# A change to a kernel

A Trainium2 kernel in raw Bass. Each change is traced through the code before it is run; then its result is given, and at the end why.

## The inputs

From the reference program:

~~~python
D_MODEL = 1024
BATCH = 1
SEQ = 512
DEPTH = 1
N_META = 16
CHUNK = 64
PAD_FRONT = (-N_META) % CHUNK
CONV_W = 4
RMS_EPS = 1e-6
L2_EPS = 1e-6
LB_FLOOR = 1e-30
A_HEADS = 4
A_DK = 128
A_DV = 128
B_HEADS = 4
B_DK = 128
B_DV = 128
C_HEADS = 4
C_DK = 64
C_DV = 128
C_GK_RANK = 16
C_GK_NORM = 16.0
BRANCH_W = 512
N_BRANCH = 3
N_GROUPS = 4
EXP_PER_GROUP = 8
EXPERT_HIDDEN = 256
TOP_K = 2
IN_SPLITS = (
    A_HEADS * A_DK,
    A_HEADS * A_DK,
    A_HEADS * A_DV,
    A_HEADS * A_DV,
    B_HEADS * (2 * B_DK + B_DV),
    B_HEADS,
    B_HEADS,
    B_HEADS * B_DV,
    C_HEADS * C_DK,
    C_HEADS * C_DK,
    C_HEADS * C_DV,
    C_GK_RANK,
    C_HEADS * C_DV,
    N_BRANCH * D_MODEL,
)
IN_COLS = sum(IN_SPLITS)
kernel_name = "hybrid_hgrn2_gdn_gla_hmoe"
~~~

The reference program's inputs, by name, type and shape:

~~~text
x: float32 [1, 512, 1024]
meta_tokens: float32 [16, 1024]
norm_mix: float32 [1, 1024]
w_in: float32 [1, 1024, 8728]
hgrn_lb_logits: float32 [1, 512]
hgrn_norm: float32 [1, 128]
gdn_conv: float32 [1, 4, 1536]
gdn_a_log: float32 [1, 4]
gdn_dt_bias: float32 [1, 4]
gdn_norm: float32 [1, 128]
gla_gk_w2: float32 [1, 16, 256]
gla_gk_b: float32 [1, 256]
gla_norm: float32 [1, 128]
w_branch: float32 [1, 3, 512, 1024]
w_out: float32 [1, 1024, 1024]
norm_ffn: float32 [1, 1024]
router_group_w: float32 [1, 1024, 4]
router_group_b: float32 [1, 4]
router_expert_w: float32 [1, 1024, 32]
router_expert_b: float32 [1, 32]
expert_w_gate: float32 [1, 4, 8, 1024, 256]
expert_w_up: float32 [1, 4, 8, 1024, 256]
expert_w_down: float32 [1, 4, 8, 256, 1024]
norm_final: float32 [1024]
~~~

## The kernel

This version passes the check below. Parts that the changes do not touch are left out, as marked.

~~~python
import numpy as np
import concourse.bass as bass
from concourse import mybir
from contextlib import ExitStack
F32 = mybir.dt.float32
I32 = mybir.dt.int32
ALU = mybir.AluOpType
ACT = mybir.ActivationFunctionType
AX = mybir.AxisListType
P = 128
D = 1024
KD = D // P
# ... lines 13 to 15 left out
LEVELS = 7
PADTOK = P + SEQ
NTP = NT + 1
NB, BW = 3, 512
NG, NE, HID = 4, 8, 256
NX = NG * NE
SLOTS = 64
# ... lines 23 to 30 left out
R_NORM, R_LB, R_AN, R_BN, R_CN, R_CONV, R_GKB, R_FFN = 0, 8, 12, 13, 14, 15, 63, 65
NROWS = R_FFN + KD
QUARTER = P // 4
K_ID, K_SEL = 0, P
K_INC = K_SEL + QUARTER
K_STR, K_UP, K_LOW = K_INC + P, K_INC + 2 * P, K_INC + (2 + LEVELS) * P
# ... lines 37 to 44 left out
def constants():
# ... lines 46 to 51 left out
    for l in range(LEVELS):
        up = ((s ^ t) >> l == 1) & (s < t)
# ... lines 54 to 65 left out
    def __init__(self, sem, names, base=0):
        self.sem, self.names, self.at, self.base = sem, names, 0, base
        self.index = {n: k + 1 for k, n in enumerate(names)}
        assert len(self.index) == len(names)
    def after(self, name, i=0):
# ... lines 71 to 75 left out
    def did(self, name):
        assert self.names[self.at % len(self.names)] == name, (name, self.names[self.at % len(self.names)])
        self.at += 1
        return self.sem, 1
def hybrid_trunk(nc, x, meta_tokens, norm_mix, w_in, hgrn_lb_logits, hgrn_norm, gdn_conv, gdn_a_log,
# ... lines 81 to 84 left out
    with ctx:
# ... lines 86 to 88 left out
        def sem(name):
            if name not in sems:
                sems[name] = ctx.enter_context(nc.semaphore(name))
            return sems[name]
        C = sb("C", [P, KCOLS])
        ident, inc, strict = C[:, K_ID:K_ID + P], C[:, K_INC:K_INC + P], C[:, K_STR:K_STR + P]
        reset = C[:, K_RESET:K_RESET + TOK]
        def up(l):
            return C[:, K_UP + l * P:K_UP + (l + 1) * P]
# ... lines 98 to 108 left out
        gates = sb("gates", [P, NB * KD, SEQ])
        yT = sb("yT", [P, NB * BW // P, SEQ])
        ARENA = 29684
# ... lines 112 to 114 left out
        KH, TH = KD // 2, SEQ // 2
# ... lines 116 to 118 left out
        ring = arena[:, o:o + RING * KD * P].rearrange("p (s k c) -> p s k c", s=RING, k=KD)
# ... lines 120 to 122 left out
        WORK = o
# ... lines 124 to 131 left out
        def bank(n, w=512):
            return ps[:, n * 512:n * 512 + w]
# ... lines 134 to 180 left out
        def setup_late_loads(sp):
            sp.dma_start(C[:, K_INC:], consts[:, K_INC:]).then_inc(sem("consts_loaded"), 16)
            sp.dma_start(bcol[:, 0:4], gdn_a_log[0:1, :].broadcast_to([P, 4])).then_inc(sem("small_loaded"), 16)
            sp.dma_start(bcol[:, 4:8], gdn_dt_bias[0:1, :].broadcast_to([P, 4])).then_inc(sem("small_loaded"), 16)
# ... lines 185 to 191 left out
        def setup_vector(v):
            def square(name, src, r, out_):
                v.tensor_tensor_reduce(scr[0:r], src, src, 1.0, 0.0, ALU.mult, ALU.add, accum_out=out_).then_inc(*dve0.did(name))
            def diagonal(i):
                v.wait_ge(*act0.after(f"rs{i}"))
                v.tensor_scalar(diag[:, i * P:(i + 1) * P], ident, ssq[:, i:i + 1], None, ALU.mult).then_inc(*dve0.did(f"d{i}"))
# ... lines 198 to 213 left out
            v.tensor_scalar(dmeta, ident[0:META, 0:META], ssq[0:META, 4:5], None, ALU.mult).then_inc(*dve0.did("dm"))
# ... lines 215 to 255 left out
        def setup_scalar(a):
# ... lines 257 to 260 left out
            def root(i, r, square):
                a.wait_ge(*square)
                a.activation(r, r, ACT.Ln, bias=eps_c[0:r.shape[0]], scale=1.0 / D).then_inc(*act0.did(f"ln{i}"))
# ... lines 264 to 282 left out
        def setup_tensor(t):
# ... lines 284 to 291 left out
            for i in range(NT):
# ... lines 293 to 299 left out
                if i == 0:
                    t.wait_ge(sem("rows_loaded"), 16 * 8)
                    t.transpose(bank(6, NROWS), rowsb, ident[0:NROWS, 0:NROWS]).then_inc(*pe0.did("rows"))
# ... lines 303 to 309 left out
        A_R, B_R, C_R, CH = 4, 4, 2, 2
# ... lines 311 to 346 left out
        def upper_parts(stage, r):
            at = running_bank(stage, r) * 512 + TH
# ... lines 349 to 351 left out
        def gate_rows(stage, r):
            row = {"a": 0, "b": KD, "c": 2 * KD}[stage] + 2 * r
# ... lines 354 to 376 left out
        class Order:
            def __init__(self, name, names):
                self.sem, self.names, self.at = sem(name), names, 0
# ... lines 380 to 383 left out
            def did(self, name):
                assert self.names[self.at] == name, (name, self.names[self.at])
                self.at += 1
                return self.sem, 1
# ... lines 388 to 514 left out
        HP = P // 2
# ... lines 516 to 527 left out
        def mixers_sync(sp):
            for n, (stage, seg, r) in enumerate(blocks):
# ... lines 530 to 533 left out
                if stage == "m":
                    src = bv[:, 0:KD, r * P:(r + 1) * P] if seg == "ab" else bv[:, KD + r % 2 * 2:KD + r % 2 * 2 + 2, r // 2 * 512:(r // 2 + 1) * 512]
                else:
                    at = block_columns(stage, seg, r)
                    src = wv[:, :, at:at + P]
# ... lines 539 to 541 left out
                sp.dma_start(dst, src).then_inc(sem(f"block_loaded{n % RING}"), 16)
        def mixers_gpsimd(g):
# ... lines 544 to 574 left out
            for r in range(B_R):
                g.wait_ge(*(b_pe.after(f"o.{r - 1}") if r else a_pe.after(f"o.{A_R - 1}")))
                g.dma_start(t5(b_gr), rv[0, r].unsqueeze(0).broadcast_to([P, NTP, P])).then_inc(sem("decay_rows"), 16)
                g.dma_start(t5(b_br), rv[1, r].unsqueeze(0).broadcast_to([P, NTP, P])).then_inc(sem("beta_rows"), 16)
            for r in range(C_R):
                mix_weights("g", r)
        def mixers_tensor(t):
# ... lines 582 to 590 left out
            def wait_for_bank(stage, seg, r):
# ... lines 592 to 628 left out
                else:
                    t.wait_ge(*c_dve.after(f"y_{CH - 1}.{C_R - 1}"))
# ... lines 631 to 756 left out
            def block_products(n, lhs, rhs, l):
                for c in range(first_tile(l), NTP):
                    lo, hi = (slice(c * P + h * HP, c * P + (h + 1) * HP) for h in range(2))
                    at = slice(c * HP, (c + 1) * HP)
# ... lines 761 to 825 left out
            for r in range(A_R):
# ... lines 827 to 838 left out
                if r == 2:
# ... lines 840 to 842 left out
                    t.transpose(bank(7)[0:20, P:2 * P], q_beta, ident).then_inc(*pe0.did("gbrow"))
# ... lines 844 to 882 left out
            for r in range(B_R):
# ... lines 884 to 899 left out
                t.wait_ge(*b_dve.after(f"U.{r}"))
# ... lines 901 to 912 left out
                for l in LB:
                    t.wait_ge(*b_dve.after(f"Db.{r}" if l == 1 else f"D{l - 1}.{r}"))
# ... lines 915 to 1044 left out
        def mixers_scalar(a):
# ... lines 1046 to 1103 left out
            def softplus(q, names, r, out_, src):
                na, ne, nl = (f"{n}.{r}" for n in names)
                a.activation(out_, src, ACT.Abs).then_inc(*q.did(na))
# ... lines 1107 to 1198 left out
            for r in range(B_R):
# ... lines 1200 to 1239 left out
                def half_way(l):
                    a.wait_ge(*b_pe.after(f"Z{l}.{r}"))
                    dst, src = (by_half(b_z, l), half_banks(4, l)) if l < LEVELS - 1 else (by_half(b_z, l)[0:HP, 1], half_banks(4, l)[0:HP, 0])
                    a.activation(dst, src, ACT.Copy).then_inc(*b_act.did(f"Z{l}.{r}"))
# ... lines 1244 to 1312 left out
        def mixers_vector(v):
            def tt(q, name, out_, a_, b2, op=ALU.mult):
                v.tensor_tensor(out_, a_, b2, op).then_inc(*q.did(name))
            def pick(q, name, pm, l, src):
                v.tensor_copy(next_spare(), one_c)
                v.copy_predicated(tiles(pm), over(up(l).bitcast(I32), NT), tiles(src)).then_inc(*q.did(name))
# ... lines 1319 to 1358 left out
            def c_finish(r):
                for s in range(CH):
                    v.wait_ge(*c_act.after(f"ri_{s}.{r}"))
                    v.scalar_tensor_tensor(c_zz[s], bank(6 + s), rowsT[:, R_CN:R_CN + 1], c_ee[s], ALU.mult, ALU.mult
                                           ).then_inc(*c_dve.did(f"y1_{s}.{r}"))
                    v.wait_ge(*c_dve.after(f"y1_{s}.{r}"))
                    tt(c_dve, f"y_{s}.{r}", yT[:, 8 + 2 * r + s, :], c_zz[s], c_g[s])
# ... lines 1366 to 1393 left out
            def second_sum(stage, r):
                p, row = pair_no(stage, r), pair_rows(stage, r)[0]
                v.wait_ge(*pair_pe.after(f"P6.{p}"))
                v.wait_ge(*pair_copy.after(f"P1.{p}"))
                v.tensor_tensor(row[:, TH:], running(stage, r), row[:, 0:TH], ALU.add).then_inc(*pair_sum.did(f"U2.{p}"))
            def upper_sums(stage, r):
                p = pair_no(stage, r)
                row, below = pair_rows(stage, r)
# ... lines 1402 to 1407 left out
                v.tensor_tensor(below[:, TH:], running(stage, r), row[:, TH:], ALU.add).then_inc(*pair_sum.did(f"U3.{p}"))
                v.wait_ge(*pair_sum.after(f"U3.{p}"))
                v.tensor_tensor(row, upper_parts(stage, r), row, ALU.add).then_inc(*pair_sum.did(f"upper.{p}"))
            def lower_sums(stage, r):
                p = pair_no(stage, r)
                above, row = pair_rows(stage, r)
# ... lines 1414 to 1416 left out
                v.tensor_tensor(tiles(row, 2), tiles(lower_parts(stage, r), 2), over(row[:, TH:], 2), ALU.add).then_inc(*pair_sum.did(f"lower.{p}"))
# ... lines 1418 to 1430 left out
            def merged_last(n):
                row, sum_ = gates[:, 2 * KD + n, :], gates[:, n, :]
# ... lines 1433 to 1449 left out
                v.scalar_tensor_tensor(q_dec, q_dec, 0.0, q_la, ALU.max, ALU.add).then_inc(*dve0.did("sp"))
# ... lines 1451 to 1550 left out
            def convolve(s, c, src, r, steps=range(4)):
                n = "qkv".index(s)
                v.wait_ge(*block_done("b", s, r))
                for j in steps:
                    at = R_CONV + (3 - j) * 12 + n * 4 + r
                    wc = rowsT[:, at:at + 1]
                    if j == 0:
                        v.tensor_scalar(c, src, wc, None, ALU.mult).then_inc(*b_dve.did(f"{s}0.{r}"))
                    else:
                        v.wait_ge(*b_dve.after(f"{s}{j - 1}.{r}"))
                        v.scalar_tensor_tensor(c[:, j:], src[:, 0:TOK - j], wc, c[:, j:], ALU.mult, ALU.add).then_inc(*b_dve.did(f"{s}{j}.{r}"))
            def less(s, out_, src, sp, r):
                v.wait_ge(*b_act.after(f"l{s}.{r}"))
                v.scalar_tensor_tensor(out_, src, 0.0, sp, ALU.min, ALU.subtract).then_inc(*b_dve.did(f"t{s}.{r}"))
# ... lines 1565 to 1568 left out
            def padding():
                at = WORK + 8 * PADTOK
# ... lines 1571 to 1575 left out
            for r in range(B_R):
# ... lines 1577 to 1622 left out
                v.wait_ge(*b_dve.after(f"U.{r}"))
# ... lines 1624 to 1647 left out
                for l in LB:
                    v.wait_ge(*b_pe.after(f"EZ{l}.{r}"))
                    if l < LEVELS - 1:
                        v.tensor_copy(next_spare(), one_c)
                        v.copy_predicated(by_half(b_e, l), half_mask(up(l), l), half_banks(6, l)).then_inc(*b_dve.did(f"E{l}.{r}"))
                        v.wait_ge(*b_pe.after(f"ZD{l}.{r}"))
                        v.tensor_copy(next_spare(), one_c)
                        v.copy_predicated(by_half(b_d, l), half_mask(low(l), l), half_banks(4, l)).then_inc(*b_dve.did(f"D{l}.{r}"))
# ... lines 1656 to 1674 left out
                for c in range(NTP):
# ... lines 1676 to 1678 left out
                    if c < NT:
                        v.wait_ge(*b_pe.after(f"S{c}.{r}"))
                        src = bank(7)[:, c % 2 * P:(c % 2 + 1) * P]
                        if c == 0:
                            v.tensor_copy(b_s[:, cs], src).then_inc(*b_dve.did(f"S0.{r}"))
# ... lines 1684 to 1693 left out
            for r in range(C_R):
# ... lines 1695 to 1717 left out
                for l in LV:
# ... lines 1719 to 1721 left out
                    if l == 0:
                        for s in range(CH):
                            v.wait_ge(*c_pe.after(f"gd_{s}.{r}"))
                            tt(c_dve, f"Pd_{s}.{r}", tiles(c_pm[s]), tiles(gram_bank(s)), over(ident, NT))
# ... lines 1726 to 1748 left out
                for s in range(CH):
                    v.wait_ge(*c_pe.after(f"gr{LEVELS - 1}_{s}.{r}"))
# ... lines 1751 to 1758 stand in the diff
            v.tensor_tensor(mixed_wo[:, 0], wo_hi[:, 0:KH], wo_lo[:, 0:KH], ALU.subtract).then_inc(*out_mix.did("T1"))
            v.wait_ge(*out_mix.after("T1"))
# ... lines 1761 to 1765 left out
            for p in range(2):
                row = [[gates[:, i * KH:(i + 1) * KH, (2 * p + j) * P:(2 * p + j + 1) * P] for i in range(2)] for j in range(2)]
                s1, s2, s3, s4 = (mixed_rows[p][:, n] for n in range(4))
                v.tensor_tensor(s1, row[1][0], row[1][1], ALU.add).then_inc(*out_mix.did(f"S1.{p}"))
                v.wait_ge(*out_mix.after(f"S1.{p}"))
                v.tensor_tensor(s2, s1, row[0][0], ALU.subtract).then_inc(*out_mix.did(f"S2.{p}"))
                v.wait_ge(*out_mix.after(f"S2.{p}"))
                v.tensor_tensor(s4, row[0][1], s2, ALU.subtract).then_inc(*out_mix.did(f"S4.{p}"))
                v.tensor_tensor(s3, row[0][0], row[1][0], ALU.subtract).then_inc(*out_mix.did(f"S3.{p}"))
# ... lines 1775 to 1778 left out
        def tail():
            mixers_done = [c_dve.after(f"y_{CH - 1}.{C_R - 1}"), c_pe.after(f"ss_{CH - 1}.{C_R - 1}")]
# ... lines 1781 to 1787 left out
            nfin = gates[:, 22:24, :].rearrange("p a t -> p (a t)")
            pe2 = Steps(sem("router_pe"), ["P1.0", "P1.1", "P2.0", "P2.1", "P5.0", "P6.0", "P3.0", "P7.0", "T0", "P4.0", "P5.1", "T1",
# ... lines 1790 to 1792 left out
            place = ["rk", "pos", "sl0", "sl1", "vi", "xe", "xo", "yi"]
# ... lines 1794 to 1798 left out
            dve2 = Steps(sem("router_dve"), rows_order + choose + place + share + [n for part in more for n in part])
# ... lines 1800 to 1802 left out
            at = [0]
            def small(*shape):
                n = int(np.prod(shape))
                at[0] += n
                assert at[0] <= 900
                ap = rw[:, at[0] - n:at[0]]
# ... lines 1809 to 1814 left out
            first_part = [gates[:, 8, :], arena[:, 2 * 3 * 2 * D:2 * 3 * 2 * D + 512]]
            both_parts = gates[:, 17, :]
            last_rows = mixed_rows[1][:, 0]
            def sync(sp):
                for q in mixers_done:
                    sp.wait_ge(*q)
                for n, half in enumerate((wo_lo, wo_hi)):
                    sp.dma_start(half, w_out[0][:, n * 512:(n + 1) * 512].rearrange("(k p) d -> p k d", p=P)).then_inc(sem("out_w"), 16)
                sp.wait_ge(sem("block_done"), where["m", "ab", KD - 1] + 1)
                sp.dma_start(h, x[0].rearrange("(i p) d -> p i d", p=P)).then_inc(sem("x_again"), 16)
                load_weights(sp, 0, 0)
# ... lines 1826 to 1832 stand in the diff
                sp.dma_start(rb[:, NG:], router_expert_b[0:1, :].broadcast_to([P, NX])).then_inc(sem("tail_small"), 16)
            def scalar(a):
# ... lines 1835 to 1838 left out
                for i in range(NT):
# ... lines 1840 to 1845 left out
                    a.activation(r, r, ACT.Ln, bias=eps_c, scale=1.0 / D).then_inc(*act2.did(f"ln{i}"))
# ... lines 1847 to 1963 left out
            xi = lists[:, 0:32].bitcast(I32)
            yi = lists[:, 32:80].bitcast(I32)
            xcol = lists[:, 80:82].bitcast(I32)
# ... lines 1967 to 1988 left out
            def vector(v):
                v.wait_ge(sem("x_again"), 16)
                def turned(i, half=None):
                    lo, n = (0, KD) if half is None else (half * KD // 2, KD // 2)
                    part = "" if half is None else "ab"[half]
                    v.wait_ge(*pe2.after(f"T{i}{part}"))
                    dst = last_rows if half else u2T[:, lo:lo + n, i * P:(i + 1) * P]
                    at = (2, 5)[i // 3] * 512 + lo * P
                    v.tensor_copy(dst, ps[:, at:at + n * P].rearrange("p (k t) -> p k t", k=n)).then_inc(*dve2.did(f"t{i}{part}"))
                def add(name, n, part, *waits):
# ... lines 1999 to 2001 left out
                    v.tensor_tensor(hs, part, hs, ALU.add).then_inc(*dve2.did(name))
# ... lines 2003 to 2005 left out
                def parts(p):
# ... lines 2007 to 2009 left out
                    v.tensor_tensor(u, bank(5), u, ALU.add).then_inc(*dve2.did(f"U{p}"))
                    v.wait_ge(*dve2.after(f"U{p}"))
# ... lines 2012 to 2016 left out
                    add(f"h{n + 3}", n + 3, bank(7), pe2.after(f"P7.{p}"), dve2.after(f"h{n + 2}a"))
                    add(f"h{n + 2}b", n + 2, bank(7))
# ... lines 2019 to 2025 stand in the diff
                turned(0)
                normed(0)
# ... lines 2028 to 2038 left out
                tt("sc", lg[:, 0:first, :], bank(0, first * 36).rearrange("p (i c) -> p i c", i=first),
                   ss2[:, 0:first].unsqueeze(2).broadcast_to([P, first, 36]), ALU.mult)
# ... lines 2041 to 2043 left out
                def wide(ap, n):
                    return ap.unsqueeze(2).broadcast_to([P, NT, n])
# ... lines 2046 to 2052 left out
                tt("og", og.rearrange("p (k i) g -> p k i g", k=2), t4.unsqueeze(1).broadcast_to([P, 2, NT, NG]),
                   mx.unsqueeze(1).unsqueeze(3).broadcast_to([P, 2, NT, NG]), ALU.is_equal)
                tt("el", sel, g32, og[:, 0:NT, :].unsqueeze(3).broadcast_to([P, NT, NG, NE]), ALU.mult)
# ... lines 2056 to 2064 left out
                tt("O", chosen.rearrange("p k (i g e) -> p (k i) g e", i=NT, g=NG), og.unsqueeze(3).broadcast_to([P, 2 * NT, NG, NE]),
                   o12.unsqueeze(2).broadcast_to([P, 2 * NT, NG, NE]), ALU.mult)
                tt("M", mm_, chosen[:, 0, :], chosen[:, 1, :], ALU.add)
                tt("num", numbered, by_expert, NUM.unsqueeze(2).broadcast_to([P, 2 * NT, NX]), ALU.mult)
# ... lines 2069 to 2076 left out
                ts("vi", vi, held, -1.0, ALU.mult, float(NOWHERE), ALU.add)
                ts("xe", xi[0:SLOTS, 0:NX // 2], vi[0:SLOTS, 0:NX:2], WHERE, ALU.bitwise_and)
                ts("xo", xi[SLOTS:P, 0:NX // 2], vi[SLOTS:P, 1:NX:2], WHERE, ALU.bitwise_and)
# ... lines 2080 to 2086 stand in the diff
            sgm = [gates[:, 8, 2 * P + n * P:2 * P + (n + 1) * P] for n in range(2)]
            hT = [gates[:, 9, n * P:(n + 1) * P] for n in range(2)]
            yr = [gates[:, n, :] for n in (10, 11, 17)]
            wgv = expert_w_gate[0].rearrange("g e (p k) h -> (g e) p (k h)", p=P)
# ... lines 2091 to 2097 stand in the diff
            masks, spare_rows = C[:, K_UP:K_UP + WP], gates[:, 18:22, :].rearrange("p a t -> p (a t)")
            weights = [in_one(ARENA - KD * D - WX), in_one(WX), in_one(0), in_one(ARENA - WX),
                       (apart, yT[:, 8:12, :].rearrange("p a t -> p (a t)")),
                       ((masks, spare_rows), gates[:, 12:16, :].rearrange("p a t -> p (a t)"))]
            def gate_and_up(n):
                w_up = weights[n][0]
                return w_up if isinstance(w_up, tuple) else (w_up[:, 0, :], w_up[:, 1, :])
            class Each:
# ... lines 2106 to 2109 left out
                def of(self, e):
                    return self.sem, e + 2
            pair_turned, pair_read = (Each(f"pair_{n}") for n in ("turned", "read"))
# ... lines 2113 to 2129 stand in the diff
                                            in_offset=bass.IndirectOffsetOnAxis(ap=which, axis=0),
                                            bounds_check=SEQ - 1, oob_is_err=False)
            def send_rows(g, rows, which):
                return g.indirect_dma_start(out=y_dram, out_offset=bass.IndirectOffsetOnAxis(ap=which, axis=0),
                                            in_=rows, in_offset=None,
# ... lines 2135 to 2142 stand in the diff
                sp.wait_ge(*pe2.after("P1.1"))
                sp.wait_ge(*out_mix.after("T1"))
# ... lines 2145 to 2154 stand in the diff
                sp.wait_ge(*pe2.after("P3.1"))
                load_down(sp, 3, 3)
                sp.wait_ge(*pe2.after("P7.1"))
                load_second(sp, 3, 3)
# ... lines 2159 to 2161 left out
                sp.wait_ge(*pe2.after("lg"))
                load_down(sp, 4, 4)
# ... lines 2164 to 2202 stand in the diff
                    if j and between:
                        between()
                    for half in range(2):
                        at = j * D + half * 512
                        mm = t.matmul(bank(6 + b)[half * SLOTS:(half + 1) * SLOTS, :], hT[b][:, j * SLOTS:(j + 1) * SLOTS],
                                      weights[n][1][:, at:at + 512], start=(j == 0), stop=(j == 1))
                return mm
            def half_of(n):
                return xT[n // 2 % 2][:, :, n % 2 * SLOTS:(n % 2 + 1) * SLOTS]
            def etensor(t):
# ... lines 2213 to 2231 stand in the diff
                    if e >= 2:
                        t.wait_ge(*hT_read.of(e - 2))
                    t.transpose(bank(4 + e % 2, P), hid[e % 2], ident).then_inc(h_turned.sem, 1)
                def down(e, between=None):
                    t.wait_ge(*hT_read.of(e))
                    t.wait_ge(sem(f"expert_wd{e % U}"), e // U * 16 + 16)
                    if e >= 2:
                        t.wait_ge(*y_read.of(e - 2))
# ... lines 2240 to 2247 stand in the diff
                    if e % 2:
                        turn((e + 3) // 2)
                    turn_hidden(e + 1)
                    down(e)
                    if e == 7:
                        t.wait_ge(*dve2.after("et"))
                        for n in range(2 * NT):
                            for half in range(2):
                                mm = t.matmul(bank(5)[half * SLOTS:(half + 1) * SLOTS, 256:256 + EXTRA], at_slot[:, n, :], at_tile[:, n, :],
# ... lines 2257 to 2259 left out
                up(NX - 3)
# ... lines 2261 to 2264 left out
                up(NX - 2)
                down(NX - 3)
                turn_hidden(NX - 2)
                up(NX - 1)
                down(NX - 2, lambda: turn_hidden(NX - 1))
                down(NX - 1)
            def escalar(a):
                for q in (sig_made, y_read):
                    q.begin(a)
                def sigmoid(e):
                    a.wait_ge(*up_made.of(e))
                    if e >= 2:
                        a.wait_ge(*hidden_made.of(e - 2))
                    a.activation(sgm[e % 2], bank(2 + e % 2, P), ACT.Sigmoid).then_inc(sig_made.sem, 1)
                def result(e):
                    a.wait_ge(*made.of(e))
                    if e >= YR:
                        a.wait_ge(sem(f"expert_stored{e % YR}"), e // YR * 16)
                    a.activation(yr[e % YR], bank(6 + e % 2), ACT.Copy).then_inc(y_read.sem, 1)
# ... lines 2284 to 2293 left out
            def evector(v):
# ... lines 2295 to 2341 left out
                def extra_lists():
# ... lines 2343 to 2345 left out
                    ts("xx", xi[:, NX // 2:], vi[:, 0:EXTRA], WHERE, ALU.bitwise_and)
                    ts("yx", yi[:, NX:], held_x, -2.0, ALU.mult, C[:, K_HALF:K_HALF + 1], ALU.add)
                def read_first_pair():
                    v.wait_ge(sem("first_rows_turned"), 1)
                    v.tensor_copy(xT[0][:, 0:4, :], bank(0).rearrange("p (k t) -> p k t", k=4)).then_inc(sem("first_rows_read"), 1)
                    v.wait_ge(*pair_turned.of(0))
                    v.tensor_copy(xT[0][:, 4:, :], bank(1).rearrange("p (k t) -> p k t", k=4)).then_inc(pair_read.sem, 1)
                def read_pair(q):
                    v.wait_ge(*pair_turned.of(q))
                    if q >= 2:
                        v.wait_ge(*up_made.of(q * 2 - 3))
                    v.tensor_copy(xT[q % 2], ps[:, 0:2 * 512].rearrange("p (k t) -> p k t", k=KD)).then_inc(pair_read.sem, 1)
                def hidden(e):
                    b = e % 2
                    v.wait_ge(*sig_made.of(e))
                    v.tensor_tensor(sgm[b], sgm[b], bank(2 + b, P), ALU.mult).then_inc(gated.sem, 1)
                    v.wait_ge(*gated.of(e))
                    if e >= 2:
                        v.wait_ge(*h_turned.of(e - 2))
                    v.tensor_tensor(hid[b], sgm[b], bank(2 + b, 2 * P)[:, P:], ALU.mult).then_inc(hidden_made.sem, 1)
                def read_hidden(e):
                    v.wait_ge(*h_turned.of(e))
                    if e >= 2:
                        v.wait_ge(*made.of(e - 2))
                    v.tensor_copy(hT[e % 2], bank(4 + e % 2, P)).then_inc(hT_read.sem, 1)
# ... lines 2371 to 2380 stand in the diff
                        read_hidden(e + 1)
                        if e + 2 < NX:
                            hidden(e + 2)
                        if e == NX - 5:
                            read_pair(NX // 2 - 1)
                    else:
                        if e % 2:
                            read_pair((e + 3) // 2)
# ... lines 2389 to 2398 left out
            def egpsimd(g):
                g.wait_ge(*pe2.after("lg"))
# ... lines 2401 to 2417 stand in the diff
                programs[e].append(f)
            ope = Steps(sem("extra_pe"), ["T0", "u0", "h0", "y0"], 1)
            oact = Steps(sem("extra_act"), ["s0", "y0"], 1)
            odve = Steps(sem("extra_dve"), ["T0", "a0", "h0", "c0"], 1)
# ... lines 2422 to 2429 left out
            def osync(sp):
                def body(j):
                    sp.wait_ge(*made.of(NX - 1))
                    for n in range(YR):
                        sp.wait_ge(sem(f"expert_stored{n}"), 16 * len(range(n, NX, YR)))
                    sp.wait_ge(sem("extra_done"), j + 1)
                    e = sp.value_load(tile_of[0:1, bass.ds(j, 1)], min_val=0, max_val=NX - 1)
                    for dst, vw in zip(gate_and_up(0), (wgv, wuv)):
                        sp.dma_start(dst, vw[bass.ds(e, 1)].rearrange("a p m -> p (a m)")).then_inc(sem("extra_w"), 16)
                    sp.dma_start(weights[0][1].rearrange("p (k d) -> p k d", k=2),
# ... lines 2440 to 2442 left out
                for n in range(YR):
                    sp.wait_ge(sem(f"expert_stored{n}"), 16 * len(range(n, NX, YR)))
            def otensor(t):
                ope.begin(t)
                def body(j):
                    t.wait_ge(*oact.rounds(j))
# ... lines 2449 to 2455 stand in the diff
                    t.wait_ge(*odve.after("h0", j))
                    t.transpose(bank(4, P), hid[0], ident).then_inc(*ope.did("h0"))
                    t.wait_ge(*odve.after("c0", j))
                    down_products(t, 0, 0).then_inc(*ope.did("y0"))
                extra(t, body)
            def oscalar(a):
                oact.begin(a)
                a.nop().then_inc(sem("extra_done"), 1)
                def body(j):
                    a.wait_ge(sem("extra_x"), j * 16 + 16)
                    a.wait_ge(*ope.after("u0", j))
                    a.activation(sgm[0], bank(2, P), ACT.Sigmoid).then_inc(*oact.did("s0"))
                    a.wait_ge(*ope.after("y0", j))
                    a.wait_ge(sem("extra_done"), j + 1)
                    a.activation(yr[0], bank(6), ACT.Copy).then_inc(*oact.did("y0"))
                extra(a, body)
            def ovector(v):
                odve.begin(v)
                def body(j):
                    v.wait_ge(sem("extra_x"), j * 16 + 16)
                    v.wait_ge(*ope.after("T0", j))
                    v.tensor_copy(xT[0], ps[:, 0:2 * 512].rearrange("p (k t) -> p k t", k=KD)).then_inc(*odve.did("T0"))
# ... lines 2478 to 2481 left out
                    v.wait_ge(*ope.after("h0", j))
                    v.tensor_copy(hT[0], bank(4, P)).then_inc(*odve.did("c0"))
                extra(v, body)
            def ogpsimd(g):
                for n in range(YR):
                    g.wait_ge(sem(f"expert_stored{n}"), 16 * len(range(n, NX, YR)))
                def body(j):
                    g.wait_ge(sem("extra_done"), j + 1)
                    g.wait_ge(*dve2.after("yi"))
                    g.tensor_copy(xcol[:, 0:1], xi[:, bass.ds(j + NX // 2, 1)]).then_inc(sem("extra_which"), 1)
# ... lines 2492 to 2498 stand in the diff
                    g.wait_ge(sem("extra_stored"), j * 16 + 16)
                    g.nop().then_inc(sem("extra_done"), 1)
# ... lines 2501 to 2503 left out
            yg = [arena[:, n * D:(n + 1) * D] for n in range(2 * NT)]
            FIRST_HALF, SECOND_HALF, WHOLE = (0, D // 2), (D // 2, D), (0, D)
            fpe = Steps(sem("final_pe"), ["sum1", "sum2l", "sum3l"])
# ... lines 2507 to 2513 stand in the diff
            def ftensor(t):
                def parts(i):
                    return (FIRST_HALF, SECOND_HALF) if i == 1 else (FIRST_HALF,)
                def choice(k, i):
                    returned(t, k, i)
                    for lo, hi in parts(i):
                        mm = t.matmul(summed[i][:, lo:hi], choice_diag[:, k, i - 1, :], yg[2 * i + k][:, lo:hi], start=False, stop=(k == 1))
                    return mm
                for i in (1, 2, 3):
                    for lo, hi in parts(i):
                        t.matmul(summed[i][:, lo:hi], ident, h[:, i, lo:hi], start=True, stop=False)
# ... lines 2525 to 2533 left out
            def fvector(v):
                def normed(i, src, part, name):
                    lo, hi = part
                    v.scalar_tensor_tensor(h[:, i, lo:hi], src, ss2[:, i:i + 1], nfin[:, lo:hi], ALU.mult, ALU.mult).then_inc(*fdve.did(name))
                def weighted(k, i, part, name):
                    lo, hi = part
# ... lines 2540 to 2545 stand in the diff
                weighted(0, 0, WHOLE, "a0")
                v.wait_ge(*fdve.after("a0"))
# ... lines 2548 to 2558 left out
                for i in (2, 3):
                    v.wait_ge(*fact.after(f"rs{i}"))
                    normed(i, summed[i], FIRST_HALF, f"o{i}l")
                    normed(i, h[:, i, D // 2:], SECOND_HALF, f"o{i}h")
            def fscalar(a):
                a.preload_act_table_set("natural_log_exp_and_others")
                def square(src, part, total, name):
                    lo, hi = part
                    a.activation(scr2[:, lo:hi], src, ACT.Square, accum_out=total).then_inc(*fact.did(name))
                def root(i, last, bias):
                    r = ss2[:, i:i + 1]
                    a.wait_ge(*fact.after(last))
                    a.activation(r, r, ACT.Ln, bias=bias, scale=1.0 / D).then_inc(*fact.did(f"ln{i}"))
# ... lines 2572 to 2580 left out
                for i, order in ((2, "hl"), (3, "lh")):
                    part_sum, bias = ej[:, 2 * i - 4:2 * i - 3], ej[:, 2 * i - 3:2 * i - 2]
                    for n, part in enumerate(order):
                        a.wait_ge(*(fpe.after(f"sum{i}l") if part == "l" else fdve.after(f"b{i}h")))
                        if i == 2:
                            a.wait_ge(*fact.after("s1"))
                        else:
                            a.wait_ge(*fact.after(f"s2{part}"))
                        src, at = (summed[i], FIRST_HALF) if part == "l" else (h[:, i, D // 2:], SECOND_HALF)
                        square(src, at, ss2[:, i:i + 1] if n else part_sum, f"s{i}{part}")
                        if n == 0:
                            a.wait_ge(*fact.after(f"s{i}{part}"))
                            a.activation(bias, part_sum, ACT.Identity, bias=eps_c, scale=1.0 / D).then_inc(*fact.did(f"part{i}"))
# ... lines 2594 to 2645 left out
~~~

## The check

Each version is built for the chip and then run in the instruction-level simulator with its race detector on. The run must end, and the outputs must be finite and agree with the reference within bounds. A version can fail by a data race, a semaphore race, a deadlock, NaN or inf, wrong values, a read of memory that it has not written, or a refusal by the build. The simulator fills memory that was never written with NaN and refuses most reads of bytes that still belong to an earlier tile. The race detector takes semaphore waits and drains, with what follows from them, as order. Queue order serves between TensorE's matmuls and transposes, except in the row-tile case below; on another engine it does not order a compute instruction's write after an earlier compute instruction's read, whatever the distance. It also counts as data races, when nothing orders them, two engines on one PSUM bank and 32-partition quadrant, reads included; two matmuls from different row tiles of one tiling mode into one bank and quadrant; and two Pool instructions in which different Q7 cores both read or both write the same 16 partitions, the cores being counted from each operand's start partition. A wait on an engine's compute instruction covers its earlier compute instructions. Most reads of SBUF or PSUM bytes last written under another tensor's name are refused, padding included.

## Change 1, to the kernel above

~~~diff
--- before.py
+++ after.py
@@ -1751,8 +1751,8 @@
                     v.wait_ge(*c_dve.after(f"P{LEVELS - 2}_{s}.{r}"))
                     pick(c_dve, f"P{LEVELS - 1}_{s}.{r}", c_pm[s], LEVELS - 1, gram_bank(s))
             merged(KD - 2)
+            c_finish(C_R - 1)
             merged(KD - 1)
-            c_finish(C_R - 1)
             for n in range(KD // 2):
                 merged_last(n)
             v.wait_ge(sem("out_w"), 32)
@@ -1826,7 +1826,6 @@
                 sp.wait_ge(sem("block_done"), len(blocks))
                 sp.wait_ge(*m_dve.after(f"h{KD - 1}"))
                 sp.dma_start(nf, norm_ffn[0:1, :].broadcast_to([P, D])).then_inc(sem("tail_small"), 16)
-                sp.dma_start(nfin, norm_final.unsqueeze(0).broadcast_to([P, D])).then_inc(sem("tail_small"), 16)
                 sp.dma_start(wr[:, :, 0:NG], router_group_w[0].rearrange("(k p) c -> p k c", p=P)).then_inc(sem("tail_small"), 16)
                 sp.dma_start(wr[:, :, NG:], router_expert_w[0].rearrange("(k p) c -> p k c", p=P)).then_inc(sem("tail_small"), 16)
                 sp.dma_start(rb[:, 0:NG], router_group_b[0:1, :].broadcast_to([P, NG])).then_inc(sem("tail_small"), 16)
@@ -2019,7 +2018,7 @@
                 for p in range(2):
                     add(f"h{4 * p}a", 4 * p, bank(2 + p), pe2.after(f"P2.{p}"))
                     add(f"h{4 * p}", 4 * p, first_part[p], act2.after(f"r{p}"), dve2.after(f"h{4 * p}a"))
-                v.wait_ge(sem("tail_small"), 96)
+                v.wait_ge(sem("tail_small"), 80)
                 v.tensor_tensor(wr, wr, rowsT[:, R_FFN:R_FFN + KD].unsqueeze(2).broadcast_to([P, KD, NG + NX]), ALU.mult
                                 ).then_inc(*dve2.did("wn"))
                 parts(0)
@@ -2080,7 +2079,7 @@
                 ts("yi", yi[:, 0:NX], held, -2.0, ALU.mult, C[:, K_HALF:K_HALF + 1], ALU.add)
             for e, f in (("sync", sync), ("scalar", scalar), ("vector", vector), ("tensor", tensor)):
                 programs[e].append(f)
-            xr = [gates[:, 2 * n:2 * n + 2, :].rearrange("p a t -> p (a t)") for n in range(2)]
+            xr = gates[:, 0:2, :].rearrange("p a t -> p (a t)")
             xT = [gates[:, 4 + 2 * n:6 + 2 * n, :].rearrange("p a t -> p (a t)").rearrange("p (k t) -> p k t", k=KD)
                   for n in range(2)]
             hid = [gates[:, 8, n * P:(n + 1) * P] for n in range(2)]
@@ -2091,7 +2090,7 @@
             wuv = expert_w_up[0].rearrange("g e (p k) h -> (g e) p (k h)", p=P)
             wdv = expert_w_down[0].rearrange("g e (k p) d -> (g e) p k d", p=P)
             WX, WP, PAIR = 3 * 2 * D, 2 * D, 2 * SLOTS
-            U, YR, LATE, BY_HALF = 6, len(yr), 2, 2
+            U, GP, YR, LATE, BY_HALF = 6, 7, len(yr), 2, 2
             def in_one(at):
                 return (arena[:, at:at + 2 * WP].rearrange("p (w x) -> p w x", w=2), arena[:, at + 2 * WP:at + WX])
             apart = (arena[:, 2 * WX + 828:2 * WX + 828 + WP], arena[:, ARENA - KD * D:ARENA - KD * D + WP])
@@ -2113,17 +2112,27 @@
             up_made, h_turned, made = (Each(f"expert_{n}") for n in ("up", "h_turned", "out"))
             sig_made, gated, hidden_made, hT_read, y_read = (
                 Each(f"expert_{n}") for n in ("sigmoid", "gated", "hidden", "hT_read", "y_read"))
-            def load_gate(sp, n, e):
-                sp.dma_start(gate_and_up(n)[0], wgv[e]).then_inc(sem(f"expert_wu{n}"), 16)
+            last_place = [gates[:, n:n + 2, :].rearrange("p a t -> p (a t)") for n in (22, 2)]
+            def gate_rows_of(e, k):
+                place, at = e % GP, k
+                view = gate_and_up(place)[0] if place < U else last_place[k // 4]
+                if place == U:
+                    at = k % 4
+                return view[:, at * HID:(at + 1) * HID]
+            def load_gate(sp, e):
+                place = e % GP
+                if place < U:
+                    sp.dma_start(gate_and_up(place)[0], wgv[e]).then_inc(sem(f"expert_wg{place}"), 16)
+                else:
+                    for n, part in enumerate(last_place):
+                        sp.dma_start(part, wgv[e][:, n * D:(n + 1) * D]).then_inc(sem(f"expert_wg{place}"), 16)
             def load_second(sp, n, e):
                 sp.dma_start(gate_and_up(n)[1], wuv[e]).then_inc(sem(f"expert_wu{n}"), 16)
-            def load_up(sp, n, e):
-                load_gate(sp, n, e)
-                load_second(sp, n, e)
             def load_down(sp, n, e):
                 sp.dma_start(weights[n][1].rearrange("p (k d) -> p k d", k=2), wdv[e]).then_inc(sem(f"expert_wd{n}"), 16)
             def load_weights(sp, n, e):
-                load_up(sp, n, e)
+                load_gate(sp, e)
+                load_second(sp, n, e)
                 load_down(sp, n, e)
             def fetch_rows(g, rows, which):
                 return g.indirect_dma_start(out=rows, out_offset=None, in_=u2_dram,
@@ -2135,8 +2144,8 @@
                                             bounds_check=4 * SEQ - 1, oob_is_err=False)
             def esync(sp):
                 load_weights(sp, 1, 1)
-                load_gate(sp, 4, 4)
-                load_gate(sp, 5, 5)
+                load_gate(sp, 4)
+                load_gate(sp, 5)
                 def keep_rows(i):
                     sp.wait_ge(*dve2.after(f"u{i}"))
                     sp.dma_start(u2_dram[i * P:(i + 1) * P, :], u2[:, i, :]).then_inc(sem("rows_kept"), 16)
@@ -2145,10 +2154,10 @@
                 load_second(sp, 4, 4)
                 sp.wait_ge(*pe2.after("P2.1"))
                 sp.wait_ge(*out_mix.after("T4"))
-                load_gate(sp, 3, 3)
+                load_gate(sp, 3)
                 keep_rows(0)
                 sp.wait_ge(*pe2.after("P5.1"))
-                load_gate(sp, 2, 2)
+                load_gate(sp, 2)
                 keep_rows(1)
                 sp.wait_ge(*pe2.after("P6.1"))
                 load_second(sp, 2, 2)
@@ -2164,39 +2173,40 @@
                 sp.wait_ge(sem("rows_kept"), 16 * NT)
                 load_second(sp, 5, 5)
                 load_down(sp, 5, 5)
+                load_gate(sp, U)
                 for e in range(NX - U):
                     if e < BY_HALF:
                         sp.wait_ge(sem("gate_weights_used"), e + 1)
-                        load_gate(sp, e % U, e + U)
+                        load_gate(sp, e + GP)
                         sp.wait_ge(*up_made.of(e))
                         load_second(sp, e % U, e + U)
                         continue
                     sp.wait_ge(*up_made.of(e))
-                    load_up(sp, e % U, e + U)
+                    load_second(sp, e % U, e + U)
+                    if e + GP < NX:
+                        load_gate(sp, e + GP)
                 for e in range(NX - U - LATE, NX - U):
                     sp.wait_ge(*made.of(e))
                     load_down(sp, e % U, e + U)
-            def turn_rows(t, n, half_turned=None):
+                sp.wait_ge(*up_made.of(NX - 1 - (NX - 1 - U) % GP))
+                sp.dma_start(nfin, norm_final.unsqueeze(0).broadcast_to([P, D])).then_inc(sem("last_norm"), 16)
+            def turn_rows(t, half_turned=None):
                 for k in range(KD):
-                    mm = t.transpose(bank(k // 4)[:, k % 4 * P:(k % 4 + 1) * P], xr[n][:, k::KD], ident)
+                    mm = t.transpose(bank(k // 4)[:, k % 4 * P:(k % 4 + 1) * P], xr[:, k::KD], ident)
                     if half_turned and k == KD // 2 - 1:
                         mm.then_inc(half_turned, 1)
                 return mm
-            def up_products(t, n, b, toks, gate_used=None, rest_of_rows=None):
-                w_up = weights[n][0] if gate_used is None else gate_and_up(n)
-                for w in range(2 if isinstance(w_up, tuple) else 1):
+            def up_products(t, n, b, toks, e=None, gate_used=None, rest_of_rows=None):
+                for w in range(2):
                     if w and gate_used:
                         mm.then_inc(gate_used, 1)
                     for k in range(KD):
                         if rest_of_rows and w == 0 and k == KD // 2:
                             t.wait_ge(*rest_of_rows)
+                        row = gate_rows_of(e, k) if w == 0 and e is not None else gate_and_up(n)[w][:, k * HID:(k + 1) * HID]
                         for half in range(2):
-                            dst = bank(2 + b)[half * SLOTS:(half + 1) * SLOTS, 0:2 * P]
-                            if isinstance(w_up, tuple):
-                                dst, src = dst[:, w * P:(w + 1) * P], w_up[w].rearrange("p (k h) -> p k h", k=KD)[:, k, half * P:(half + 1) * P]
-                            else:
-                                src = w_up.rearrange("p w (k h) -> p w k h", k=KD)[:, :, k, half * P:(half + 1) * P]
-                            mm = t.matmul(dst, toks[:, k, :], src, start=(k == 0), stop=(k == KD - 1))
+                            dst = bank(2 + b)[half * SLOTS:(half + 1) * SLOTS, w * P:(w + 1) * P]
+                            mm = t.matmul(dst, toks[:, k, :], row[:, half * P:(half + 1) * P], start=(k == 0), stop=(k == KD - 1))
                 return mm
             def down_products(t, n, b, between=None):
                 for j in range(2):
@@ -2213,19 +2223,20 @@
                 for q in (pair_turned, up_made, h_turned, made):
                     q.begin(t)
                 def turn(q):
-                    t.wait_ge(sem(f"pair_x{q % 2}"), q // 2 * 16 + 16)
+                    t.wait_ge(sem("pair_x"), q * 16 + 16)
                     if q:
                         t.wait_ge(*pair_read.of(q - 1))
-                    turn_rows(t, q % 2, None if q else sem("first_rows_turned")).then_inc(pair_turned.sem, 1)
+                    turn_rows(t, None if q else sem("first_rows_turned")).then_inc(pair_turned.sem, 1)
                 def up(e):
-                    t.wait_ge(sem(f"expert_wu{e % U}"), e // U * 32 + 32)
+                    t.wait_ge(sem(f"expert_wg{e % GP}"), (e // GP + 1) * (16 if e % GP < U else 32))
+                    t.wait_ge(sem(f"expert_wu{e % U}"), e // U * 16 + 16)
                     if e == 0:
                         t.wait_ge(sem("first_rows_read"), 1)
                     else:
                         t.wait_ge(*pair_read.of(e // 2))
                     if e >= 2:
                         t.wait_ge(*hidden_made.of(e - 2))
-                    up_products(t, e % U, e % 2, half_of(e), sem("gate_weights_used") if e < BY_HALF else None,
+                    up_products(t, e % U, e % 2, half_of(e), e, sem("gate_weights_used") if e < BY_HALF else None,
                                 None if e else pair_read.of(0)).then_inc(up_made.sem, 1)
                 def turn_hidden(e):
                     t.wait_ge(*hidden_made.of(e))
@@ -2240,8 +2251,8 @@
                     down_products(t, e % U, e % 2, between).then_inc(made.sem, 1)
                 turn(0)
                 up(0)
+                up(1)
                 turn(1)
-                up(1)
                 turn_hidden(0)
                 for e in range(NX - 5):
                     up(e + 2)
@@ -2371,10 +2382,10 @@
                 weights_of_choices()
                 read_first_pair()
                 extra_tiles()
-                read_pair(1)
                 first_extra_tile()
                 hidden(0)
                 hidden(1)
+                read_pair(1)
                 read_hidden(0)
                 for e in range(NX - 1):
                     if e >= NX - 5:
@@ -2401,17 +2412,16 @@
                 g.wait_ge(sem("rows_kept"), 16 * NT)
                 g.wait_ge(*dve2.after("xo"))
                 def fetch_pair(q):
-                    if q >= 2:
-                        g.wait_ge(*pair_turned.of(q - 2))
-                    fetch_rows(g, xr[q % 2], xi[:, q:q + 1]).then_inc(sem(f"pair_x{q % 2}"), 16)
+                    if q:
+                        g.wait_ge(*pair_turned.of(q - 1))
+                    fetch_rows(g, xr, xi[:, q:q + 1]).then_inc(sem("pair_x"), 16)
                 fetch_pair(0)
                 fetch_pair(1)
                 g.wait_ge(*dve2.after("yi"))
                 fetch_pair(2)
-                fetch_pair(3)
                 for e in range(NX):
-                    if e % 2 and (e + 3) // 2 + 2 < NX // 2:
-                        fetch_pair((e + 3) // 2 + 2)
+                    if e % 2 and (e + 3) // 2 + 1 < NX // 2:
+                        fetch_pair((e + 3) // 2 + 1)
                     g.wait_ge(*y_read.of(e))
                     send_rows(g, yr[e % YR], yi[:, e:e + 1]).then_inc(sem(f"expert_stored{e % YR}"), 16)
             for e, f in (("sync", esync), ("scalar", escalar), ("vector", evector), ("tensor", etensor), ("gpsimd", egpsimd)):
@@ -2449,7 +2459,7 @@
                     t.wait_ge(*odve.rounds(j))
                     t.wait_ge(*y_read.of(NX - 1))
                     t.wait_ge(sem("extra_x"), j * 16 + 16)
-                    turn_rows(t, 0).then_inc(*ope.did("T0"))
+                    turn_rows(t).then_inc(*ope.did("T0"))
                     t.wait_ge(sem("extra_w"), j * 48 + 48)
                     t.wait_ge(*odve.after("T0", j))
                     up_products(t, 0, 0, half_of(0)).then_inc(*ope.did("u0"))
@@ -2492,7 +2502,7 @@
                     g.tensor_copy(xcol[:, 1:2], yi[:, bass.ds(j + NX, 1)]).then_inc(sem("extra_which"), 1)
                     g.wait_ge(sem("extra_which"), j * 2 + 2)
                     g.nop().then_inc(sem("extra_seen"), 1)
-                    fetch_rows(g, xr[0][0:SLOTS, :], xcol[0:SLOTS, 0:1]).then_inc(sem("extra_x"), 16)
+                    fetch_rows(g, xr[0:SLOTS, :], xcol[0:SLOTS, 0:1]).then_inc(sem("extra_x"), 16)
                     g.wait_ge(*oact.after("y0", j))
                     g.nop().then_inc(sem("extra_seen"), 1)
                     send_rows(g, yr[0], xcol[:, 1:2]).then_inc(sem("extra_stored"), 16)
@@ -2507,7 +2517,7 @@
             fdve = Steps(sem("final_dve"), ["dg0", "dg1", "a0", "b0", "o0", "a2h", "b2h", "a3h", "o1", "b3h", "o2l", "o2h", "o3l", "o3h"])
             fact = Steps(sem("final_act"), ["s0", "ln0", "rs0", "s1", "ln1", "rs1", "s2h", "part2", "s2l", "ln2", "rs2",
                                             "s3l", "part3", "s3h", "ln3", "rs3"])
-            choice_diag = xr[0][:, 0:2 * 3 * P].rearrange("p (k i t) -> p k i t", k=2, i=3)
+            choice_diag = xr[:, 0:2 * 3 * P].rearrange("p (k i t) -> p k i t", k=2, i=3)
             summed = {1: ps[:, 0:D], 2: bank(2), 3: bank(3)}
             def returned(eng, k, i):
                 eng.wait_ge(sem(f"results_back{k}{i}"), 16)
@@ -2540,6 +2550,7 @@
                     returned(v, k, i)
                     v.scalar_tensor_tensor(h[:, i, lo:hi], yg[2 * i + k][:, lo:hi], c_w[k][:, i:i + 1], h[:, i, lo:hi], ALU.mult, ALU.add
                                            ).then_inc(*fdve.did(name))
+                v.wait_ge(sem("last_norm"), 16)
                 for k in range(2):
                     v.tensor_tensor(choice_diag[:, k], ident.unsqueeze(1).broadcast_to([P, 3, P]),
                                     c_w[k][:, 1:4].unsqueeze(2).broadcast_to([P, 3, P]), ALU.mult).then_inc(*fdve.did(f"dg{k}"))
~~~

### Trace

1. Hunks in order.
- H1: `c_finish(C_R - 1)` moves before `merged(KD - 1)` on VectorE.
- H2, H3: the `nfin` load leaves `tail_small`; the wait goes from 96 to 80.
- H4: `xr` becomes one buffer, `gates` rows 0:2; rows 2:4 are freed.
- H5: `GP = 7`.
- H6 to H8: `last_place` is `gates` rows 22:24 and 2:4; gate weights cycle over 7 places on `expert_wg{place}`; `expert_wu` counts only second weights.
- H9: new load order in `esync`; the `nfin` load comes late on `last_norm`; `up_products` always runs w = 0, 1 separately.
- H10: waits in `turn` and `up`.
- H11, H12: `up(1)` before `turn(1)`; `read_pair(1)` after `hidden(1)`.
- H13: `fetch_pair` uses one buffer and one semaphore `pair_x`.
- H14 to H17: renames to `xr`; `fvector` waits `last_norm`.

2. `tail_small`. Printed loads after the change: `nf`, two into `wr`, two into `rb`, so 5 × 16 = 80, equal to the new wait. Before, six gave 96. A second engine still waiting for 96 would hang; none is printed, and the left-out lines are not judged.

3. Gate counts. Initial loads: e = 0 (`load_weights(sp, 0, 0)`), 1, 4, 5, 3, 2, then `load_gate(sp, U)` for e = 6. The loop loads e + 7 for e = 0..25 while e + 7 < 32, so 7..31. Each gate is loaded once. Place 6 holds e = 6, 13, 20, 27 with two DMAs each; `up` waits `(e // GP + 1) * 32` = 32, 64, 96, 128. Place 0: e = 0, 7, 14, 21, 28 wait 16, 32, 48, 64, 80. Can a later increment meet an earlier wait? The load for e + 7 is issued after `up_made.of(e)` or `gate_weights_used >= e + 1`, both incremented by matmuls behind the wait in `up(e)`. One generation is in flight at a time.

4. Second weights. `expert_wu{n}` now gets 16 per generation, and `e // U * 16 + 16` gives 16 for e = 0..5, 32 for e = 6, and 96 for e = 31 (place 1: 1, 7, 13, 19, 25, 31). The load `load_second(sp, 2, 2)` through `load_second(sp, 5, 5)` are all printed; each reload follows `up_made.of(e)`.

5. Overwrite of gate places. For e ≥ 2 the gate of e + 7 lands on place e % 7, last read by `up(e)`, whose last matmul increments `up_made`. For e = 0, 1, `gate_used` is attached to the last w = 0 matmul. Places below 6 are `gate_and_up(place)[0]`, disjoint from `[1]` and from the down weights, so gate place and up place may differ freely. `osync` writes `gate_and_up(0)` after `made.of(NX - 1)`, which covers `up(28)` and `up(30)`.

6. Shapes. `wgv[e]` is 128 × 2048; each `last_place` part is 2 × 512 = 1024 columns, matching `n * D:(n + 1) * D`. `gate_rows_of` takes part k // 4 at column (k % 4) × 256. With `e is None` the extra path reads `gate_and_up(0)[w]`, where `osync` writes.

7. Is `load_gate(sp, U)` ordered after earlier users of rows 22:24 and 2:4? Rows 22, 23 are read through `merged_last` (`gates[:, 2 * KD + n]`) and the merge stage; SP has already waited `m_dve.after(f"h{KD - 1}")`, where the old `nfin` load stood, and it is now later. Rows 2:4 are read by `row` in the `out_mix` steps and by the output products. SP has waited `pe2.after("lg")` and `rows_kept`, the same pair that guarded the old gather into `xr[1]` on GpSimd (`g.wait_ge(*pe2.after("lg"))`, `rows_kept`); `u{i}` on VectorE covers the earlier `out_mix` reads, and `lg` covers the earlier matmuls. The old fetch also waited `xo`; no printed routing operand lies in rows 2:4.

8. `nfin` reload. The wait is `up_made.of(31 - 25 % 7)` = `of(27)`, the last reader of place 6. Its gate DMA completed before `up(27)` started. `fvector` waits `last_norm >= 16` before its first `normed`. All rows are under the name `gates`.

9. PSUM in `up_products`. Previously one group wrote 256 columns; now w = 0 writes columns 0:128 and w = 1 columns 128:256, each with `start=(k == 0)`. The Trainium skill, PSUM — Partial Sum Buffer, states that a first matmul clears the written bits over the bank and quadrants but not the data, and warns of two groups open at once. The w = 0 group finishes all eight k before w = 1 starts, so its data stays. The halves write partitions 0:64 and 64:128, different quadrants. K = 128, so no row tiles differ.

10. Pair fetches. Explicit: 0, 1, 2. Loop: e = 1 gives (4 // 2) + 1 = 3, e = 3 gives 4, e = 25 gives 15, e = 27 gives 16, refused by `< 16`. All sixteen appear. `fetch_pair(q)` waits `pair_turned.of(q - 1)`, the last transpose reading `xr`; that transpose follows the wait `pair_x >= q * 16`, so only one gather is in flight and `q * 16 + 16` is unambiguous. With skipped out-of-range indices, unwritten rows of `xr` hold older contents of rows 0:2, written earlier under `gates`; stale slots feed only their own output rows.

11. Deadlock at the start? TensorE: `turn(0)`, `up(0)`, `up(1)`, `turn(1)`, `turn_hidden(0)`. `up(1)` needs `pair_read.of(0)`. `hidden(1)` needs `sig_made.of(1)`, hence `up(1)`, which does not need pair 1. `turn(1)` needs fetch 1, needing only `turn(0)`. `read_pair(1)` then precedes `read_hidden(0)`; `turn_hidden(0)` follows `turn(1)`. `up(2)` needs `pair_read.of(1)`, now available. `fetch_pair(2)` waits `turn(1)`, which needs nothing later from GpSimd.

12. Steady state. GpSimd at e = 1 waits `pair_turned.of(2)`; TensorE runs `turn(2)` at its e = 1, needing fetch 2, `pair_read.of(1)`, and `up(3)` before it. `send_rows(1)` is held until then. Who waits for it? `result(4)` through `expert_stored1`, far after `turn(2)`. In general GpSimd at odd e waits `turn((e + 3) // 2)`, issued at TensorE trip e, after `down(e - 1)`, which waits `y_read.of(e - 3)`, needing the send of e − 6, already issued. At e = 25 the wait is `turn(14)`, TensorE trip 25, inside `range(27)`. `turn(15)` stands in left-out lines 2261 to 2264; fetch 15 is ready without it. SP at trip e waits `up(e)`, needing loads from trips e − 7 and e − 6. No cycle forms.

13. `read_pair(1)` writes `xT[1]`, rows 6:8, later than before; banks 0, 1 are read after `pair_turned.of(1)`, and `turn(1)` waits `pair_read.of(0)`. Bank 0 use by `extra_tiles` is not printed.

14. H1. `c_finish` waits `ri_{s}` from ScalarE and reads banks 6, 7, now ahead of `merged(KD - 1)`. A cycle needs `ri` to depend on `merged(7)`; the bodies of `merged` and of the mixer programs are left out. `did` asserts order per queue: `c_dve` and `m_dve` are separate, so neither order changes. The printed TensorE wait on `y_{CH - 1}.{C_R - 1}` is met earlier than before.

15. `choice_diag` writes `xr` rows 0:2, as `xr[0]` did; the added wait only delays it.

16. No printed fault was found. The riskiest new access is `load_gate(sp, U)` into rows 2:4 and 22:24, closed by `sp.wait_ge(*pe2.after("lg"))` and the `rows_kept` wait; the `nfin` rewrite is closed by `up_made.of(27)`. The open risk is H1, decided by unseen lines. The forecast is a pass.

Verdict before the run: it passes the check (chance of passing: 80 in 100).

### Result

The version passed the check. It also gave the right result on a Trainium2 chip.

## Why change 1 passed

A near version failed with a data race:

~~~text
RaceCondition: Single-core race (core 0)
WRITE(gates) without proper synchronization with prior op WRITE(gates) that updates expert_wg6 to 112, but this WRITE only waited on expert_wg6 >= 96. Both are SDMA packets (numbered per (queue, engine) ring, over the whole run, in the order their producers registered them): prior is packets on HWDGE queue of SP (qSPDynamicHW) engines 0,1,2,3,4,5,6,7,8,9,10,11,12,13,14,15 (#171 on engine 0); current is packets on HWDGE queue of SP (qSPDynamicHW) engines 0,1,2,3,4,5,6,7,8,9,10,11,12,13,14,15 (#182 on engine 0): same ring (engine 0), but no packet from #171 up to (not including) #182 carries DMB [cut]
[cut]
~~~

From that version to this one:

~~~diff
--- before.py
+++ after.py
@@ -2186,8 +2186,9 @@
                     if e + GP < NX:
                         load_gate(sp, e + GP)
-                sp.dma_start(nfin, norm_final.unsqueeze(0).broadcast_to([P, D])).then_inc(sem("last_norm"), 16)
                 for e in range(NX - U - LATE, NX - U):
                     sp.wait_ge(*made.of(e))
                     load_down(sp, e % U, e + U)
+                sp.wait_ge(*up_made.of(NX - 1 - (NX - 1 - U) % GP))
+                sp.dma_start(nfin, norm_final.unsqueeze(0).broadcast_to([P, D])).then_inc(sem("last_norm"), 16)
             def turn_rows(t, half_turned=None):
                 for k in range(KD):
~~~

The tightest place is `gates` rows 22:24. They serve both as `last_place[0]` (gate place 6, experts 6, 13, 20, 27) and as `nfin`.

In the near version the `nfin` load followed the loop whose last wait is `up_made.of(25)`. That covers `up(20)`, which waited `expert_wg6 >= 96`, the value in the message. The gate of expert 27 is issued at trip 20, and its two DMAs take `expert_wg6` to 112 and 128. The message's prior write (112) is the first of them, into rows 22:24, the only part of place 6 that `nfin` overlaps; counting SP's printed loads from it (#171) through trips 20 to 25 puts the `nfin` load at #182, as in the message. Both writes come from SP's queue. The Trainium skill, DMA: Bandwidth & Descriptors, states that a shared queue does not order two DMAs' writes and only the completion semaphore does; the message agrees. On a chip either write could land last, or `up(27)` could read norm values as weights (not run).

The passing version waits `up_made.of(NX - 1 - (NX - 1 - U) % GP)`, which is `of(27)`. `up(27)` waited `expert_wg6 >= 128` and is the last reader of place 6.

The move alone likely suffices too (not run). The load now follows `made.of(25)`, and TensorE trip 25 issues `up(27)` before `down(25)`; by the check's rule, a wait on an engine's compute instruction covers its earlier compute instructions.

The trace in hindsight. Step 8 decided it: `of(27)` recounts correctly and closes the access that the near version broke. Step 16 ranked `load_gate(sp, U)` as riskier.

Step 7 rested on left-out lines in "Rows 22, 23 are read through `merged_last`": the only printed call runs n = 0..3, which gives rows 16 to 19.

Step 9 is false in "Previously one group wrote 256 columns" as a general claim: places 4 and 5 (tuples) and e = 0, 1 already used two groups of 128.

Steps 2, 13 and 14, and `turn(15)` in step 12, rested on left-out lines; step 7 also leaned on the old gather's waits. The pass settles these doubts for the check, the `c_finish` reorder included.

To carry over. When a late DMA reuses rows that belong to a rotating weight place, compute the last index that maps to that place. Then check that the issuing engine waits on that index's consumer, because the loop's final wait may cover only the generation before.
